# A change to a kernel

A Trainium2 kernel in raw Bass. Each change is traced through the code before it is run; then its result is given, and at the end why.

## The inputs

From the reference program:

~~~python
D_MODEL = 1024
BATCH = 1
SEQ = 512
DEPTH = 1
DEC_BATCH = 1
DEC_SEQ = 512
PAST_LEN = 128
RET_HEADS = 4
RET_DK = 128
RET_DV = 256
RET_CHUNK = 128
ATT_GROUPS = ((128, 1), (512, 4), (2048, 16))
ATT_HEADS_PER_GROUP = 8
ATT_HEADS = ATT_HEADS_PER_GROUP * len(ATT_GROUPS)
ATT_DH = 64
N_EXPERTS = 16
EC_CAPACITY_FACTOR = 2
EXPERT_HIDDEN = 2048
ROPE_THETA = 10000.0
EPS = 1e-6
N_BRANCHES = 2
RQ = RET_HEADS * RET_DK
RV = RET_HEADS * RET_DV
AQ = ATT_HEADS * ATT_DH
A_OUT = ATT_HEADS_PER_GROUP * ATT_DH
IN_COLS = 2 * RQ + 2 * RV + 3 * AQ + N_BRANCHES * D_MODEL
kernel_name = "hybrid_retention_dilated_attn_ec_moe_encoder"
_drawn_inputs = setup_inputs
def setup_inputs(seed: int = 0) -> dict:
    key = jax.random.key(seed)
    ks = jax.random.split(key, 20)
    f32 = jnp.float32
    def nrm(k, shape, scale):
        return jax.random.normal(k, shape, f32) * scale
    base_decay = jnp.log(1.0 - 2.0 ** (-5.0 - jnp.arange(RET_HEADS, dtype=f32)))
    return {
        "x_prompt": nrm(ks[0], (BATCH, SEQ, D_MODEL), 1.0),
        "x_sample": nrm(ks[1], (DEC_BATCH, DEC_SEQ, D_MODEL), 1.0),
        "norm_mix": 1.0 + nrm(ks[2], (DEPTH, D_MODEL), 0.02),
        "w_in": nrm(ks[3], (DEPTH, D_MODEL, IN_COLS), D_MODEL ** -0.5),
        "ret_log_decay_fwd": base_decay[None] * jnp.exp(nrm(ks[4], (DEPTH, RET_HEADS), 0.1)),
        "ret_log_decay_bwd": base_decay[None] * jnp.exp(nrm(ks[5], (DEPTH, RET_HEADS), 0.1)),
        "ret_norm": 1.0 + nrm(ks[6], (DEPTH, RV), 0.02),
        "w_ret_out": nrm(ks[7], (DEPTH, RV, D_MODEL), RV ** -0.5),
        "w_att_out": nrm(ks[8], (DEPTH, A_OUT, D_MODEL), A_OUT ** -0.5),
        "w_out": nrm(ks[9], (DEPTH, D_MODEL, D_MODEL), D_MODEL ** -0.5),
        "norm_ffn": 1.0 + nrm(ks[10], (DEPTH, D_MODEL), 0.02),
        "w_router": nrm(ks[11], (DEPTH, D_MODEL, N_EXPERTS), D_MODEL ** -0.5),
        "w_exp_gate": nrm(ks[12], (DEPTH, N_EXPERTS, D_MODEL, EXPERT_HIDDEN), D_MODEL ** -0.5),
        "w_exp_up": nrm(ks[13], (DEPTH, N_EXPERTS, D_MODEL, EXPERT_HIDDEN), D_MODEL ** -0.5),
        "w_exp_down": nrm(ks[14], (DEPTH, N_EXPERTS, EXPERT_HIDDEN, D_MODEL), EXPERT_HIDDEN ** -0.5),
        "norm_final": 1.0 + nrm(ks[15], (D_MODEL,), 0.02),
    }
def setup_inputs(seed=0):
    import zlib
    import numpy as np
    out = dict(_drawn_inputs(seed))
    spreads = {}
    factors = {'norm_mix': 3.18, 'ret_norm': 4.974, 'norm_ffn': 3.349, 'norm_final': 2.857}
    for name, (base, spread) in spreads.items():
        noise = np.random.default_rng([zlib.crc32(name.encode()), seed]).standard_normal(out[name].shape)
        drawn = base * np.exp(spread * noise) if base else spread * noise
        out[name] = __import__('jax').numpy.asarray(drawn.astype(out[name].dtype))
    for name, factor in factors.items():
        out[name] = (out[name] * factor).astype(out[name].dtype)
    return out
~~~

## The kernel

This version passes the check below. Parts that the changes do not touch are left out, as marked.

~~~python
from contextlib import ExitStack, contextmanager
import numpy as np
import concourse.bass as bass
from concourse import mybir
F32 = mybir.dt.float32
F32R = mybir.dt.float32r
BF16 = mybir.dt.bfloat16
F16 = mybir.dt.float16
U32 = mybir.dt.uint32
ALU = mybir.AluOpType
ACT = mybir.ActivationFunctionType
AXX = mybir.AxisListType.X
P = 128
D = 1024
KC = D // P
T = 512
NB = 2
NT = T // P
RH, RDK, RDV = 4, 128, 256
NG, HG, DH = 3, 8, 64
# ... lines 21 to 23 left out
RES = 4
WIN0 = 64
BLOCK = P // RES
# ... lines 27 to 34 left out
PIECES = ((0, 3), (3, 6), (6, 8))
HALVES = ((0, 4), (4, 8))
# ... lines 37 to 45 left out
OPENING = ((0, 2), (2, 5), (5, 8))
BEGUN = 5
NORM2_PLACE = (0, 3, 1, 2)
WARM_START, WARM_FIRST, WARM_GATHER, WARM_SPLIT, WARM_NORM = 3, 1, 6, 2, 4
WARM_ROUNDS = {1: 1, 2: 1, 3: 1, 4: 1, 5: 1, 6: 1, 7: 1}
MK = 2
MN = 1024
# ... lines 53 to 56 left out
START = 1
# ... lines 58 to 60 left out
    def n(self, more=0):
        return self.items + (self.k + more)
# ... lines 63 to 84 left out
def head_schedule():
# ... lines 86 to 88 left out
    for word in order.split():
# ... lines 90 to 92 left out
        kind, u, i = tiles.pop(0)
# ... lines 94 to 123 left out
def opening_schedule(follows):
    if not follows:
        first = [("Z", WARM_START), ("X", 0), ("F", 0), ("H", 0), ("Z", WARM_FIRST), ("F", 1), ("Q", 2, 0),
# ... lines 127 to 130 left out
    first = [("H", 0), ("Y", 3), ("L", 1), ("Q", 2, 0), ("M", 3), ("H", 1), ("P", 2, 0), ("W", 0), ("N", 2),
# ... lines 132 to 156 left out
def hybrid_encoder(nc, x, w_a, w_b, w_c, w_ca, w_d, w_router, gain_c, gain_rows, decays, norm_final,
# ... lines 158 to 160 left out
    with ctx:
        base = 16512
        cursor = [base]
        def put(name, shape, dt, at=None):
# ... lines 165 to 238 left out
        rot = [put(f"rot{i}", [P, T], F32)[0] for i in range(2)]
        crossed = [put(f"crossed{i}", [P, T], F32)[0] for i in range(2)]
# ... lines 241 to 325 left out
        bank = [ctx.enter_context(nc.psum_tensor(f"bank{i}", [P, 2, 512], F32)) for i in range(4)]
        ps_proj, ps_tr, ps_sc, ps_out = bank
        logits = [a[:, k, 0:NE] for a in (ps_sc, ps_out) for k in range(2)]
        ps_g, ps_t, ps_u, ps_d = bank
        def sem(name):
            return ctx.enter_context(nc.semaphore(name))
# ... lines 332 to 341 left out
        s_proj = sem("tile_projected")
        s_pair_hi = sem("first_group_rotated_hi")
        s_pair_lo = sem("first_group_rotated_lo")
        s_turned_hi = sem("retention_rotated_hi")
        s_turned_lo = sem("retention_rotated_lo")
        s_first_half = sem("values_and_gates_half_projected")
        s_proj_free = [sem(f"projection_read{i}") for i in range(2)]
# ... lines 349 to 363 left out
        s_vlo = sem("retention_values_rests")
        s_xms = sem("token_mean_square_ready")
        s_xstd = sem("token_deviation_ready")
        s_ms = sem("mean_square_ready")
        s_bias = sem("half_mean_square_scaled")
        s_std = sem("deviation_ready")
# ... lines 370 to 376 stand in the diff
        s_swish = sem("retention_gate_ready")
        s_rvar = sem("retention_inverse_variance")
        s_rrstd = sem("retention_rstd")
        s_rn = sem("retention_normalised")
        s_sm = sem("masked_scores")
        s_same = sem("row_matching_ready")
# ... lines 383 to 428 left out
        s_stored = [sem(f"result_stored{i}") for i in range(2)]
        s_row = sem("last_rows_summed")
        s_rowsq = sem("last_rows_mean_square")
        s_rowvar = sem("last_rows_inverse_variance")
        s_rowrstd = sem("last_rows_rstd")
        s_rowout = sem("last_rows_normalised")
        s_rowgain = sem("last_rows_gained")
        s_rows_stored = sem("last_rows_stored")
        s_apart_sp, s_apart_dve, s_apart_pool, s_apart_pe = (
            sem(f"apart_{n}") for n in ("sync", "vector", "gpsimd", "tensor"))
        n_tables = 6
        primed = [*s_wlo, s_proj, s_rope, *s_tr_free, s_lo, *s_proj_free, s_out,
                  *s_out_free, *s_sc_free, s_sm, s_merged, s_scaled, s_added_seen]
        def apart(eng, spacer):
            eng.sem_inc(spacer, 1)
        def mixer_tallies():
            return {"w": Tally(2), "proj": Tally(2), "tr": Tally(2), "sc": Tally(2), "out": Tally(2),
                    "turn": Tally(2), "ret": Tally(), "score": Tally(2),
                    "step": Tally(2), "mix": Tally(), "hi": Tally(), "lo": Tally(),
                    "link": Tally(), "piece": Tally(), "half": Tally(), "first": Tally(), "pair": Tally(), "turned": Tally(),
                    "cut": Tally(), "swap": Tally(), "raw0": Tally(), "raw1": Tally()}
        def some(*names):
            return {k: v for k, v in mixer_tallies().items() if k in names}
# ... lines 452 to 456 left out
        def natural(i):
            return slice(i * P, (i + 1) * P)
        def head_rows(a):
            return slice(DH * a, DH * (a + 1))
# ... lines 461 to 463 left out
        def tile_read(eng, proj):
            eng.wait_ge(s_proj_free[proj.slot], START + proj.lap + 1)
# ... lines 466 to 486 left out
        def kept_rows(r):
            row = RES * P
# ... lines 489 to 491 left out
        def _(sp):
            t = some("w", "proj", "out", "swap")
            w = t["w"]
            def load_unit(src, size):
                sp.wait_ge(s_wlo[w.slot], START + w.lap)
                sp.dma_start(w_raw[w.slot][:, 0:size], src).then_inc(s_wraw[w.slot], 16)
                w.k += 1
            def shift_values():
# ... lines 500 to 504 left out
                sp.wait_ge(s_kept, t["swap"].n() * 16 + 16)
# ... lines 506 to 532 left out
            def load_first_unit(part):
                if part == 0:
                    sp.wait_ge(s_wlo[w.slot], START + w.lap)
                lo, hi = OPENING[part]
# ... lines 537 to 546 left out
            for b in range(NB):
# ... lines 548 to 557 left out
                if b == 0:
                    for dst, src in ((mask0[:, :], mask0_c),
                                     (mask12[:, :], mask12_c), (dist[:, :], dist_c), (gain[:, :], gain_c),
                                     (decay_all[:, :, :], decays), (router[:, :, :], w_router)):
                        sp.dma_start(dst, src).then_inc(s_tables, 16)
                load_pair(0, 1)
                sp.wait_ge(s_proj, START + b * PER_BATCH["proj"])
# ... lines 565 to 580 left out
                sp.wait_ge(s_proj, done + GATES_DONE)
# ... lines 582 to 584 left out
                sp.wait_ge(s_proj, done + ATT_OUT_DONE)
# ... lines 586 to 591 left out
                if b < NB - 1:
                    sp.wait_ge(s_proj, done + COLUMNS_DONE)
                    apart(sp, s_apart_sp)
                    load_tokens(b + 1, range(NT))
            sp.wait_ge(s_proj, START + NB * PER_BATCH["proj"])
# ... lines 597 to 612 left out
            def load_down(e, f):
                for j in range(4):
                    row = MN * f + MK * P * j
# ... lines 616 to 636 left out
        @block.gpsimd
        def _(pool):
            for each in primed:
                pool.sem_inc(each, START)
            t = some("turn", "proj", "w", "piece")
            turn, proj, w, piece = t["turn"], t["proj"], t["w"], t["piece"]
            def add_rotation(u, g, opening=0):
                if opening and u == 0 and g > 0:
                    pool.wait_ge(s_store_n[g + 1], 16 * opening)
                tile_read(pool, proj)
                pool.tensor_tensor(rotated(u, g, turn), rot[turn.slot][:, :], crossed[turn.slot][:, :],
                                   ALU.add).then_inc(s_rope, 1)
                turn.k += 1
                proj.k += 1
            def split_piece(size, part):
                lo, hi = PIECES[part]
                cols = slice(size // 8 * lo, size // 8 * hi)
                piece.k += 1
                pool.wait_ge(s_whi, piece.n())
                apart(pool, s_apart_pool)
                ins = pool.tensor_tensor(w_lo[w.slot][:, cols], w_raw[w.slot][:, cols],
                                         w_hi[w.slot][:, cols].bitcast(F32), ALU.subtract)
                if hi == 8:
                    ins.then_inc(s_wlo[w.slot], 1)
                    w.k += 1
            def run(schedule, sizes=None, opening=0):
                sizes = list(sizes) if sizes else None
                for what, *arg in schedule:
# ... lines 665 to 668 left out
                    if what == "W" and sizes is None:
# ... lines 670 to 769 left out
        def _(pe):
            t = some("w", "proj", "tr", "sc", "out", "turn", "ret", "step", "half", "turned", "pair", "cut", "swap")
            w, proj, tr, sc, outs = t["w"], t["proj"], t["tr"], t["sc"], t["out"]
            def project_values(part, i):
# ... lines 774 to 776 left out
                if part == 0 and i < 2:
                    pe.wait_ge(s_proj_free[tile.slot], START + tile.lap)
# ... lines 779 to 786 left out
                if part == 1:
                    last.then_inc(s_proj, 1)
# ... lines 789 to 791 left out
            def project(tokens, opening=None, begin=0, end=None):
                wh, wl = (by_group(a[w.slot][:, :]) for a in (w_hi, w_lo))
                if begin == 0:
                    pe.wait_ge(s_proj_free[proj.slot], START + proj.lap)
# ... lines 796 to 804 left out
                if end is None:
                    last.then_inc(s_proj, 1)
                    proj.k += 1
            def project_pair(wh, wl):
                pe.wait_ge(s_proj_free[proj.slot], START + proj.lap)
# ... lines 810 to 813 left out
                last.then_inc(s_proj, 1)
                proj.k += 1
                t["turn"].k += 1
            def project_out(half, i, mixed):
                pe.wait_ge(s_proj_free[proj.slot], START + proj.lap)
# ... lines 819 to 830 left out
                last.then_inc(s_proj, 1)
                proj.k += 1
            def project_turned(chunks, hi, lo, cc, ready=None, halves=False, begin=0, end=None, later=0):
# ... lines 834 to 838 left out
                if begin == 0:
                    pe.wait_ge(s_proj_free[tile.slot], START + tile.lap)
# ... lines 841 to 851 left out
                if end is None:
                    last.then_inc(s_proj, 1)
# ... lines 854 to 865 left out
            def attention_step(what, arg):
# ... lines 867 to 869 left out
                elif what == "S":
                    i = arg[0]
                    if i == 0:
                        pe.wait_ge(s_pair_lo, t["pair"].n())
                        pe.wait_ge(s_rope, scored[0])
# ... lines 875 to 887 left out
                elif what == "I":
                    pe.wait_ge(s_same, 1)
                    all_read(pe, s_sc_free, sc)
                    pe.wait_ge(s_spread, t["swap"].n(1))
# ... lines 892 to 904 left out
                elif what == "V":
                    all_read(pe, s_tr_free, tr)
                    all_read(pe, s_out_free, outs)
                    pe.wait_ge(s_shifted, t["swap"].n() * 16 * RES)
# ... lines 909 to 922 left out
            def retention_step(what, arg, split):
                ret, cut = t["ret"], t["cut"]
                if what == "K":
                    j = arg[0]
                    pe.wait_ge(s_turned_lo, t["turned"].n())
                    pe.wait_ge(s_sc_free[sc.slot], START + sc.lap)
# ... lines 929 to 933 left out
                elif what == "O":
                    i = arg[0]
                    if i == 0:
                        all_read(pe, s_sc_free, sc)
                        pe.wait_ge(s_swish, ret.n(1))
# ... lines 939 to 951 left out
                elif what == "A":
                    c = arg[0]
                    pe.wait_ge(s_rn, ret.n(1))
# ... lines 955 to 961 left out
            turned, operand, begun, scored = {}, {}, {}, [0]
# ... lines 963 to 1179 left out
            keep_busy(WARM_SPLIT, ps_proj[:, 0, :])
            operand_ready(1)
            gate_cols(True)
            up_cols()
            with rolled(pe, NE - 1, mt, {"unit": 24, "slot": 24, "tr": 6, "step": 2}) as e:
                expert(e, False)
            expert(NE - 1, True)
        @block.scalar
        def _(act):
            t = some("w", "proj", "tr", "sc", "out", "turn", "ret", "score", "mix", "hi", "first", "turned", "swap",
                     "raw0", "raw1")
            w, proj, tr, sc, outs = t["w"], t["proj"], t["tr"], t["sc"], t["out"]
            began, spun = [0], {}
            def loaded(transfers):
                raw = t[("raw0", "raw1")[w.slot]]
                raw.k += transfers
                act.wait_ge(s_wraw[w.slot], 16 * raw.n())
            def split_unit(size, part=None):
                lo, hi = (0, 8) if part is None else part if part in HALVES else PIECES[part]
                cols = slice(size // 8 * lo, size // 8 * hi)
                if lo == 0:
                    loaded(NG if size == KC * NBC else 1)
                act.wait_ge(s_proj, START + began[0])
                act.activation(w_hi[w.slot][:, cols], w_raw[w.slot][:, cols], ACT.Copy)\
                    .then_inc(s_whi, 1)
                if hi == 8:
                    w.k += 1
            def split_out(n):
                loaded(1)
                act.wait_ge(s_proj, START + began[0])
                act.activation(out_hi[n], shaped(w_raw[w.slot], n), ACT.Copy).then_inc(s_whi, 1)
                w.k += 1
            def operand_hi(dst, src, scale=1.0):
                act.activation(dst, src, ACT.Copy, scale=scale).then_inc(s_hi, 1)
                t["hi"].k += 1
# ... lines 1215 to 1232 stand in the diff
                if mixed:
                    for each in s_store_x:
                        act.wait_ge(each, 16 * b)
            def attention_step(what, arg, opening=0):
                score = t["score"]
                if what == "R":
                    u, i = arg
                    slot, count = spun.pop((u, i))
                    src = rot[slot][:, :]
                    act.wait_ge(s_rope, START + count)
                    if u is None:
                        t["turned"].k += 1
                        act.activation(rqk_hi[:, i, :], src, ACT.Copy).then_inc(s_turned_hi, 1)
                    elif u == 0:
                        if opening:
                            stored(opening, (0,), False)
                        act.activation(qk_t[0][:, 0, :].rearrange("p (i r q) -> p r i q", i=NT, r=RES),
                                       src.rearrange("p (r i q) -> p r i q", i=NT, r=RES), ACT.Copy)\
                            .then_inc(s_pair_hi, 1)
                    else:
                        act.activation(qk_t[0][:, 1, :], src, ACT.Copy).then_inc(s_pair_hi, 1)
                elif what == "S":
                    i = arg[0]
                    sc.k += 2
                    act.wait_ge(s_sm, START + score.n(1))
                    for side, scores in enumerate((near, wide)):
                        for a in range(2):
                            last = act.activation(scores[:, i, a, :], scores[:, i, a, :], ACT.Exp,
                                                  bias=stats[:, 0, 0, side, i, a:a + 1], scale=DH ** -0.5,
                                                  accum_out=stats[:, 0, 1, side, i, a:a + 1])
                    last.then_inc(s_exp, 1)
                    score.k += 1
                elif what == "I":
                    t["swap"].k += 1
                    act.wait_ge(s_gap, t["swap"].n())
                    act.activation(share[:, :, :], gap[:, :, :], ACT.Exp).then_inc(s_share, 1)
                elif what == "T":
                    act.wait_ge(s_tr, tr.n(1))
                    act.activation(near[:, arg[0], :, :], ps_tr[:, tr.slot, :].rearrange("p (a n) -> p a n", a=2),
                                   ACT.Copy).then_inc(s_tr_free[tr.slot], 1)
# ... lines 1273 to 1277 left out
            def retention_step(what, arg):
                ret = t["ret"]
                if what == "G":
                    act.wait_ge(s_dexp, ret.n(1))
# ... lines 1282 to 1286 left out
                elif what == "O":
                    i = arg[0]
                    act.wait_ge(s_gated, ret.n() * NT + (i + 1))
# ... lines 1290 to 1292 left out
                    if i == NT - 1:
                        act.wait_ge(s_rvar, ret.n(1))
# ... lines 1295 to 1299 left out
                elif what == "h":
                    two = slice(2 * arg[0], 2 * arg[0] + 2)
                    all_read(act, s_sc_free, sc)
                    act.activation(sd_hi[:, two, :], sd[:, two, :], ACT.Copy).then_inc(s_sdhi, 1)
                elif what == "v":
                    act.wait_ge(s_sc, sc.n())
                    act.activation(v_hi[:, :, :], v_r, ACT.Copy).then_inc(s_vhi, 1)
            scratch = norm2[:, NORM2_PLACE[NT - 1], :]
            def seam_step(what, arg, b):
# ... lines 1309 to 1339 left out
                elif what == "F":
                    lo, hi = OPENING[i]
# ... lines 1342 to 1345 left out
                    act.wait_ge(s_proj, START + began[0])
                    act.activation(by_group(w_hi[w.slot][:, :])[:, :, lo:hi, :],
                                   by_group(w_raw[w.slot][:, :])[:, :, lo:hi, :], ACT.Copy).then_inc(s_whi, 1)
# ... lines 1349 to 1358 left out
                elif what == "N":
# ... lines 1360 to 1362 left out
                    act.activation(norm2_t[:, 0:4, :], ps_tr[:, tr.slot, :].rearrange("p (c n) -> p c n", c=4),
                                   ACT.Copy).then_inc(s_tr_free[tr.slot], 1)
# ... lines 1365 to 1371 left out
            def run(schedule, kind, sizes, b=None):
                sizes = list(sizes)
                for what, *arg in schedule:
                    if what in "XFHYMNLEB" and kind == "open":
                        seam_step(what, arg, b - 1)
                    elif what == "W":
                        split_unit(sizes[0], arg[0])
                        if arg[0] == len(PIECES) - 1:
                            sizes.pop(0)
# ... lines 1381 to 1387 stand in the diff
                            began[0] = proj.n()
                        if kind == "head" and (u, i) == (2, 0):
                            act.wait_ge(s_first_half, t["first"].n(1))
                            t["first"].k += 1
                        if kind != "head":
                            if i == 0:
                                act.wait_ge(s_shifted, t["swap"].n() * 16 * RES)
                                act.wait_ge(s_out, START + outs.n())
                            if kind == "open" and b > 0 and i == 0:
                                stored(b, (1,), True)
                            projected(v_a[:, :, i, :], ps_proj[:, proj.slot, 0:NBC].rearrange("p (g n) -> p g n", g=NG))
                        elif u == 1:
                            continue
                        else:
                            if i == 0:
                                act.wait_ge(s_tr, tr.n())
                            sums = (ps_proj, ps_out)[i // 2][:, proj.slot, :]
                            projected(v_g[:, :, i, :], sums.rearrange("p (u n) -> p u n", u=2))
                        proj.k += 1
                    elif what in "RSITUV":
                        attention_step(what, arg, b if kind == "open" else 0)
# ... lines 1409 to 1413 left out
            for b in range(NB):
# ... lines 1415 to 1417 left out
                if b == 0:
                    act.wait_ge(s_tables, 16 * n_tables)
                    act.activation(same[:, :], mask0[:, 3 * WIN * RES:], ACT.Copy).then_inc(s_same, 1)
# ... lines 1421 to 1424 left out
                def mixed_his(first):
                    for cc in range(COLS):
                        act.wait_ge(s_merged, START + t["mix"].n(1))
# ... lines 1428 to 1440 left out
                def first_column():
                    act.wait_ge(s_sc, sc.n())
# ... lines 1443 to 1476 left out
                def next_column(n, last=None):
                    for what, u, cc in column_schedule(False):
                        if cc == 0:
                            began[0] = proj.n()
                        if u == 0:
                            act.wait_ge(s_mixed, t["mix"].n(cc + 1 - COLS))
                        if u < 2:
                            act.wait_ge(s_proj, START + proj.n(1))
                            act.activation(gates[:, u, cc, :], ps_proj[:, proj.slot, :], ACT.Sigmoid)\
                                .then_inc(s_proj_free[proj.slot], 1)
# ... lines 1487 to 1522 left out
            def expert(e):
# ... lines 1524 to 1540 left out
                act.activation(gate_now[:, 0:1], m_gate[:, bass.ds(e, 1)], ACT.Copy).then_inc(s_gnow, 1)
# ... lines 1542 to 1555 left out
            def last_expert():
# ... lines 1557 to 1565 left out
                for half, dst in enumerate((xs_hi[:, 0:KC // 2, :], xs_whole)):
                    act.wait_ge(s_mtr, mtr.n(1))
                    act.activation(dst, ps_t[:, half, :], ACT.Copy).then_inc(s_thi, 1)
                    mtr.k += 1
                act.wait_ge(s_scaled, START + NE - 1)
                act.activation(gate_now[:, 0:1], m_gate[:, NE - 1:NE], ACT.Copy).then_inc(s_gnow, 1)
# ... lines 1572 to 1584 left out
                for half, sums in enumerate((row_first, row_ms)):
                    act.wait_ge(s_row, half + 1)
                    act.wait_ge(s_ysq, NB * NT)
                    cols = slice(512 * half, 512 * (half + 1))
# ... lines 1589 to 1593 left out
                act.activation(hid[:, 512:1024], hid[:, 512:1024], ACT.Copy, scale=row_ms).then_inc(s_rowout, 1)
# ... lines 1595 to 1602 left out
            per = {"raw": 24, "slot": 24, "unit": 24, "done": 24, "tr": 6, "step": 2}
            with rolled(act, NE - 1, mt, per) as e:
                expert(e)
            last_expert()
        @block.vector
        def _(dve):
            t = some("w", "piece", "proj", "tr", "sc", "out", "turn", "ret", "score", "step", "hi", "lo",
                     "link", "mix", "turned", "pair", "cut", "swap")
            w, proj, tr, sc, outs, link = t["w"], t["proj"], t["tr"], t["sc"], t["out"], t["link"]
            spun, rests = {}, {}
            def then(ins):
                ins.then_inc(s_link, 1)
                link.k += 1
                dve.wait_ge(s_link, link.n())
            def split_unit(size, part=None):
                lo, hi = (0, 8) if part is None else part if part in HALVES else PIECES[part]
                cols = slice(size // 8 * lo, size // 8 * hi)
                dve.wait_ge(s_whi, t["piece"].n(1))
                ins = dve.tensor_tensor(w_lo[w.slot][:, cols], w_raw[w.slot][:, cols],
                                        w_hi[w.slot][:, cols].bitcast(F32), ALU.subtract)
                t["piece"].k += 1
                if hi == 8:
# ... lines 1625 to 1630 left out
                dve.tensor_tensor(out_lo[n], shaped(w_raw[w.slot], n), out_hi[n].bitcast(F32), ALU.subtract)\
                    .then_inc(s_wlo[w.slot], 1)
                t["piece"].k += 1
                w.k += 1
            def inverse(dst, src, width):
                then(dve.tensor_scalar(dst, src, 1.0 / width, EPS, ALU.mult, ALU.add))
                return dve.reciprocal(dst, dst)
            def rotate(u, i):
# ... lines 1639 to 1647 stand in the diff
                turn.k += 1
                proj.k += 1
            def share_step():
                dve.wait_ge(s_exp, t["score"].n())
                for side in range(2):
                    own = stats[:, 0, :, 1 - side, :, :].rearrange("p k i a -> p k (i a)")
                    last = dve.tensor_tensor(spread[:, :, :, side, :], own.unsqueeze(1).to_broadcast([P, NT, 2, 8]),
                                             group[:, :].unsqueeze(2).unsqueeze(3).to_broadcast([P, NT, 2, 8]), ALU.mult)
                last.then_inc(s_spread, 1)
                t["swap"].k += 1
                dve.wait_ge(s_swapped, t["swap"].n())
                then(dve.tensor_tensor(picked.rearrange("p (m i a) -> p m i a", i=NT, a=2),
                                       ps_sc[:, 0, 0:P].rearrange("p (m i a) -> p m i a", i=NT, a=2),
                                       group[:, :].unsqueeze(1).unsqueeze(3).to_broadcast([P, 16, NT, 2]), ALU.mult))
# ... lines 1662 to 1668 left out
                dve.wait_ge(s_share, t["swap"].n())
                then(dve.tensor_tensor(gap[:, :, :], share[:, :, :], sums, ALU.mult))
                then(dve.tensor_tensor(total[:, :], gap[:, 0, :], gap[:, 1, :], ALU.add))
                then(dve.reciprocal(total[:, :], total[:, :]))
                then(dve.tensor_tensor(factor[:, :, :, :].rearrange("p s g a -> p (s g a)"), share[:, 0, :], total[:, :],
                                       ALU.mult))
                for i in range(NT):
                    for side, scores in enumerate((near, wide)):
                        for a in range(2):
                            last = dve.tensor_scalar(scores[:, i, a, :], scores[:, i, a, :],
                                                     factor[:, side, i, a:a + 1], None, ALU.mult)
# ... lines 1680 to 1684 left out
            def attention_step(what, arg, att_head):
                score = t["score"]
                if what == "R" and arg[0] is None:
                    u, i = arg
                    slot = spun.pop((u, i))
                    dve.wait_ge(s_turned_hi, t["turned"].n(1))
                    dve.tensor_tensor(rqk_lo[:, i, :], rot[slot][:, :], rqk_hi[:, i, :].bitcast(F32),
                                      ALU.subtract).then_inc(s_turned_lo, 1)
                    t["turned"].k += 1
                    rests[slot] = (s_turned_lo, t["turned"].n())
                elif what == "R":
                    u, i = arg
                    slot = spun.pop((u, i))
                    src = rot[slot][:, :]
                    dve.wait_ge(s_pair_hi, t["pair"].n(1))
                    if u == 0:
                        blocks = [a.rearrange("p (i r q) -> p r i q", i=NT, r=RES) for a in (q_lo[:, :], qk_t[0][:, 0, :])]
                        dve.tensor_tensor(blocks[0], src.rearrange("p (r i q) -> p r i q", i=NT, r=RES),
                                          blocks[1].bitcast(F32), ALU.subtract).then_inc(s_pair_lo, 1)
                    else:
                        dve.tensor_tensor(k_lo[:, :], src, qk_t[0][:, 1, :].bitcast(F32), ALU.subtract)\
                            .then_inc(s_pair_lo, 1)
                    t["pair"].k += 1
                    rests[slot] = (s_pair_lo, t["pair"].n())
                elif what == "S":
                    i = arg[0]
                    if i == 0:
                        dve.wait_ge(s_out, START + outs.n())
                    dve.wait_ge(s_sm, START + score.n())
                    for a in range(2):
                        dve.wait_ge(s_sc, sc.n(1))
                        apart(dve, s_apart_dve)
                        at = 2 * P * ((0, 1, 1, 2)[i])
                        dve.tensor_tensor_reduce(
                            out=near[:, i, a, :], in0=ps_sc[:, sc.slot, 0:2 * P], in1=mask0[:, at:at + 2 * P],
                            scale=1.0, scalar=-3.0e38, op0=ALU.add, op1=ALU.max, accum_out=top[:, i, 0, a:a + 1])
                        dve.tensor_tensor_reduce(
                            out=wide[:, i, a, :], in0=ps_sc[:, sc.slot, 2 * P:4 * P], in1=mask12[:, :],
                            scale=1.0, scalar=-3.0e38, op0=ALU.add, op1=ALU.max, accum_out=top[:, i, 1, a:a + 1])\
                            .then_inc(s_sc_free[sc.slot], 1)
                        sc.k += 1
                    all_read(dve, s_sc_free, sc)
                    dve.tensor_scalar(stats[:, 0, 0, :, i, :], top[:, i, :, :], -DH ** -0.5, None, ALU.mult)\
                        .then_inc(s_sm, 1)
                    score.k += 1
# ... lines 1730 to 1745 left out
            def retention_step(what, arg, ret_head):
                ret = t["ret"]
                if what == "G":
# ... lines 1749 to 1751 left out
                    dve.scalar_tensor_tensor(decay[:, :], dist[:, :], decay_cur[:, 1:2], decay[:, :],
                                             ALU.mult, ALU.add).then_inc(s_dexp, 1)
                elif what == "K":
                    j = arg[0]
                    if j == 0:
                        dve.wait_ge(s_decay, ret.n(1))
                    dve.wait_ge(s_sc, sc.n(1))
                    at = P * (NT - 1 - j)
                    dve.scalar_tensor_tensor(sd[:, j, :], ps_sc[:, sc.slot, :], RDK ** -0.5,
                                             decay[:, at:at + T], ALU.mult, ALU.mult)\
                        .then_inc(s_sc_free[sc.slot], 1)
                    sc.k += 1
                elif what == "O":
                    i = arg[0]
                    if i == 0:
                        dve.wait_ge(s_swish, ret.n(1))
                    dve.wait_ge(s_out, START + outs.n(1))
                    dve.tensor_tensor(swish[:, i, :], ps_out[:, outs.slot, 0:RDV], swish[:, i, :],
                                      ALU.mult).then_inc(s_gated, 1)
                    outs.k += 1
                    if i == NT - 1:
                        all_read(dve, s_out_free, outs)
                        inverse(ret_inv, ret_ms, RDV).then_inc(s_rvar, 1)
                        dve.wait_ge(s_rrstd, ret.n(1))
# ... lines 1776 to 1797 left out
            def seam_step(what, arg, b):
                i = arg[-1]
                if what == "X":
# ... lines 1801 to 1805 left out
                    dve.scalar_tensor_tensor(xt[:, i, :], xt[:, i, :], x_rstd[:, i:i + 1], gain_row[:, :],
                                             ALU.mult, ALU.mult).then_inc(s_xn, 1)
                elif what == "D":
# ... lines 1809 to 1812 left out
                    else:
                        dve.wait_ge(s_ms, 2 * b * NT + i + 1)
                        dve.tensor_scalar(half_bias[:, i:i + 1], half_ms[:, i:i + 1], 1.0 / D, EPS,
                                          ALU.mult, ALU.add).then_inc(s_bias, 1)
                    dve.wait_ge(s_proj, START + proj.n(1))
                    dve.tensor_tensor(xr2[:, i, cols], ps_proj[:, proj.slot, :], xr[:, i, cols], ALU.add)\
                        .then_inc(s_proj_free[proj.slot], 1)
# ... lines 1820 to 1822 left out
                elif what == "F":
                    t["piece"].k += 1
                    last = i == len(OPENING) - 1
                    raw, hi, lo = (by_group(a[w.slot][:, :])[:, :, slice(*OPENING[i]), :] for a in (w_raw, w_hi, w_lo))
# ... lines 1827 to 1838 left out
                elif what == "M":
# ... lines 1840 to 1843 left out
                    for half in range(2):
                        cols = slice(T * half, T * (half + 1))
                        dve.scalar_tensor_tensor(norm2[:, NORM2_PLACE[i], cols], xr2[:, i, cols], rstd[:, i:i + 1],
                                                 gain_ffn[:, cols], ALU.mult, ALU.mult).then_inc(s_n2, 1)
# ... lines 1848 to 1862 left out
                elif what == "B":
                    dve.wait_ge(s_tr, tr.n(1))
                    for half in range(2):
                        row = 64 * half + 32 * b
# ... lines 1867 to 1895 left out
            def operand_lo(dst, src, hi, scale=None):
                dve.wait_ge(s_hi, t["hi"].n(1))
# ... lines 1898 to 1908 left out
            for b in range(NB):
# ... lines 1910 to 1919 left out
                def gated(u, cc):
                    dve.wait_ge(s_proj, START + proj.n(1))
                    dve.wait_ge(s_proj_free[proj.slot], START + proj.lap)
                    g = gates[:, 1 if u == 3 else 0, cc, :]
                    dve.tensor_tensor(g, ps_proj[:, proj.slot, :], g, ALU.mult)\
                        .then_inc(s_proj_free[proj.slot], 1)
# ... lines 1926 to 1930 left out
                def mixed_los(first):
                    for cc in range(COLS):
                        operand_lo(mixed_lo[:, bass.ds(first + cc, 1), :], gates[:, 0, cc:cc + 1, :],
                                   mixed_hi[:, bass.ds(first + cc, 1), :]).then_inc(s_mixed, 1)
# ... lines 1935 to 2052 left out
            def transposed_lo(hi, lo, halves=2):
                for half in range(halves):
                    dve.wait_ge(s_thi, mtr.n(1))
                    dve.tensor_tensor(part(lo, half), ps_t[:, half, :].rearrange("p (c n) -> p c n", c=4),
                                      part(hi, half).bitcast(F32), ALU.subtract).then_inc(s_tlo, 1)
# ... lines 2058 to 2083 left out
            def result(i):
                dve.wait_ge(s_yrstd, i // 2 + 1)
                dve.scalar_tensor_tensor(y_tile[i][:, :], y_tile[i][:, :], y_ms[:, i:i + 1],
                                         final_gain[:, :], ALU.mult, ALU.mult).then_inc(s_yout, 1)
            def last_expert():
# ... lines 2089 to 2113 left out
                for half in range(2):
                    cols = slice(512 * half, 512 * (half + 1))
                    dve.wait_ge(s_used, UNITS - 1 + half)
                    dve.scalar_tensor_tensor(hid[:, cols], ps_d[:, half, :], gate_now[:, 0:1], xs[:, cols],
                                             ALU.mult, ALU.add).then_inc(s_row, 1)
# ... lines 2119 to 2127 left out
                dve.tensor_scalar(hid[:, 0:512], hid[:, 0:512], row_ms, None, ALU.mult).then_inc(s_rowout, 1)
# ... lines 2129 to 2144 left out
def rope_tables():
    f = np.float32
    ret_inv = f(1.0) / np.power(f(10000.0), np.linspace(0.0, 1.0, RDK // 2, dtype=f))
    att_inv = np.power(10000.0, -np.arange(0, DH, 2) / DH).astype(f)
    t = np.arange(T)
    token = (RES * (t % P) + t // P).astype(f)
    out = []
    for inv in (ret_inv, att_inv):
# ... lines 2153 to 2159 stand in the diff
    row, col = np.arange(P)[:, None], np.arange(P)[None, :]
    j, r = row % BLOCK, row // BLOCK
    r_key, q_key = np.arange(RES)[None, :, None], np.arange(WIN)[None, None, :]
    near = []
    for ahead in (0, BLOCK // 2, WIN - BLOCK):
        gap = RES * (q_key - ahead - j[:, :, None]) + r_key - r[:, :, None]
        near.append(np.where(np.abs(gap) <= WIN0, 0.0, MASKED).reshape(P, RES, 2, BLOCK).transpose(0, 2, 1, 3)
                    .reshape(P, RES * WIN))
    first = np.concatenate(near + [np.where(row % BLOCK == col % BLOCK, 1.0, 0.0)], axis=1)
    gap = col - row
    second = np.where(np.concatenate([np.abs(gap) <= WIN0, gap % RES == 0], axis=1), 0.0, MASKED)
    return first.astype(mybir.dt.np(BF16)), second.astype(mybir.dt.np(BF16))
def distances():
    q, k = np.arange(P)[:, None, None], np.arange(P)[None, None, :]
    shift = np.arange(-(RES - 1), RES)[None, :, None]
    d = (RES * (k - q) + shift).reshape(P, 7 * P)
    return d.astype(np.float16)
def units(w):
    n, rows, cols = w.shape
    return np.ascontiguousarray(w.reshape(n, rows // P, P, cols).transpose(0, 2, 1, 3).reshape(n, P, -1))
# ... lines 2180 to 2229 left out
~~~

## The check

Each version is built for the chip and then run in the instruction-level simulator with its race detector on. The run must end, and the outputs must be finite and agree with the reference within bounds. A version can fail by a data race, a semaphore race, a deadlock, NaN or inf, wrong values, a read of memory that it has not written, or a refusal by the build. The simulator fills memory that was never written with NaN and refuses most reads of bytes that still belong to an earlier tile.

## Change 1, to the kernel above

~~~diff
--- before.py
+++ after.py
@@ -370,7 +370,6 @@
         s_xn = sem("tile_normalised")
         s_hi = sem("operand_hi")
         s_lo = sem("operand_lo")
-        s_crossed = sem("projection_halves_crossed")
         s_rope = sem("rotated")
         s_dexp = sem("decay_exponents")
         s_decay = sem("decays_ready")
@@ -1215,18 +1214,6 @@
             def projected(dst, src):
                 act.wait_ge(s_proj, START + proj.n(1))
                 act.activation(dst, src, ACT.Copy).then_inc(s_proj_free[proj.slot], 1)
-            def cross(u, i):
-                turn, width = t["turn"], DH // 2 if u is not None else RDK // 2
-                act.wait_ge(s_proj, START + proj.n(1))
-                act.wait_ge(s_rope, START + turn.n(-1))
-                for at in range(0, P, 2 * width):
-                    low, high = slice(at, at + width), slice(at + width, at + 2 * width)
-                    act.activation(crossed[turn.slot][low, :], ps_proj[high, proj.slot, :], ACT.Copy)
-                    last = act.activation(crossed[turn.slot][high, :], ps_proj[low, proj.slot, :], ACT.Copy)
-                last.then_inc(s_crossed, 1)
-                turn.k += 1
-                spun[u, i] = (1 - turn.slot, turn.n())
-                proj.k += 1
             def stored(b, norms, mixed):
                 for i in norms:
                     act.wait_ge(s_store_n[i], 16 * b)
@@ -1381,7 +1368,10 @@
                     elif what == "u":
                         began[0] = proj.n()
                     elif what == "J":
-                        cross(None if kind == "head" else arg[0], arg[1])
+                        turn = t["turn"]
+                        spun[None if kind == "head" else arg[0], arg[1]] = (turn.slot, turn.n(1))
+                        turn.k += 1
+                        proj.k += 1
                     elif what == "P":
                         u, i = arg
                         if i == 0:
@@ -1639,9 +1629,12 @@
                 turn, table = t["turn"], rope_r if u is None else rope_a
                 if turn.slot in rests:
                     dve.wait_ge(*rests.pop(turn.slot))
+                dve.wait_ge(s_proj, START + proj.n(1))
                 dve.wait_ge(s_rope, START + turn.n(-1))
-                dve.wait_ge(s_crossed, turn.n(1))
-                dve.tensor_tensor(crossed[turn.slot][:, :], crossed[turn.slot][:, :], table[:, 1, :], ALU.mult)
+                width = DH // 2 if u is not None else RDK // 2
+                for at in range(0, P, width):
+                    dst, src = slice(at, at + width), slice(at ^ width, (at ^ width) + width)
+                    dve.tensor_tensor(crossed[turn.slot][dst, :], ps_proj[src, proj.slot, :], table[src, 1, :], ALU.mult)
                 dve.tensor_tensor(rot[turn.slot][:, :], ps_proj[:, proj.slot, :], table[:, 0, :], ALU.mult)\
                     .then_inc(s_proj_free[proj.slot], 1)
                 spun[u, i] = turn.slot
@@ -2153,7 +2146,7 @@
         half = len(inv)
         row = np.arange(P)
         angle = (token[None, :] * inv[row % half][:, None]).astype(np.float64)
-        sign = np.where(row // half % 2 == 0, -1.0, 1.0)[:, None]
+        sign = np.where(row // half % 2 == 0, 1.0, -1.0)[:, None]
         out.append(np.stack([np.cos(angle), sign * np.sin(angle)], axis=1).astype(f))
     return out
 def masks():
~~~

### Trace

1. Hunks in order.
   - Semaphore `s_crossed` is dropped.
   - ACT loses `cross`, with its waits on `s_proj` and `s_rope`, its writes of `crossed[slot]` and its increment of `s_crossed`.
   - ACT's "J" branch now only records `spun` and advances `turn` and `proj`.
   - DVE's `rotate` waits on `s_proj`, then does 2 or 4 partition-shifted multiplies from `ps_proj` and `table[src, 1, :]` into `crossed[dst]`.
   - `rope_tables` flips the sign of the sine rows.

2. Names. `primed` does not list `s_crossed`, and its printed increment and its printed wait are both removed. ACT's `some(...)` includes "turn" and "proj", so the inlined lines find their tallies.

3. Does `spun` on ACT carry the same pair?
   - Before, `turn.k += 1` came first and the entry was `(1 - turn.slot, turn.n())`. For turn 0 that is slot 0, count 1; for turn 1, slot 1, count 2.
   - Now the entry is `(turn.slot, turn.n(1))` before the increment: slot 0, count 1; slot 1, count 2; turn 7 gives slot 1, count 8.
   - The key is the same, and "R" still waits `s_rope, START + count`. Equal on every trip.

4. Slices of the new multiplies.
   - Retention has width 64 and `at` in 0, 64. dst 0:64 takes src 64:128, and dst 64:128 takes src 0:64.
   - Attention has width 32 and `at` in 0, 32, 64, 96. The sources are 32:64, 0:32, 96:128 and 64:96. Each 64-row head swaps its own halves, and all 128 rows of `crossed` are written.
   - The old code copied low from high and high from low inside each block of `2 * width`, which is the same permutation.

5. Is the sign right, now that the table is read at the source row?
   - Old: the low dst row used `table[low, 1]` with sign -1, giving -sin times the high projection. New: the low dst row reads `table[high, 1]`. There `row // half % 2` is 1, and `np.where(... == 0, 1.0, -1.0)` gives -1.
   - Old high dst: +1. New: it reads `table[low, 1]`, which is +1.
   - The angle depends on `row % half`, equal for partner rows, e.g. rows 5 and 37 with half 32, or 5 and 69 with half 64. The cosine plane has no sign. Both tables come from one loop, so both flip, and `rotate` is the only printed consumer of `rope_r` and `rope_a`. The products are identical.

6. Are the operands legal for DVE?
   - in0 is PSUM, in1 is SBUF and the output is SBUF. The PSUM section of the Trainium skill allows at most one tensor input from PSUM, and there is one.
   - Starts are 0, 32, 64 and 96 for 32 rows, and 0 and 64 for 64 rows. Shapes are `[width, 512]` on all three operands, fp32, with dim 0 alone choosing partitions.
   - The VectorE section warns of a hang and a build refusal when two SBUF inputs start in different quadrants. Here only `table[src, 1, :]` is in SBUF, so `is_A` is false for these instructions. The output may start in another quadrant; in that model this only makes an instruction held.

7. Is the projection complete before DVE reads it? The new line `dve.wait_ge(s_proj, START + proj.n(1))` precedes the loop.
   - First rotated tile: `START + 5` is 6, one from Pool's priming and five from PE.
   - Could PE's increment stand in for the priming? PE first waits on `s_proj_free[...]` at START, and in `primed` `s_proj` is listed before `*s_proj_free`, so Pool primes it earlier. No.
   - Is DVE's tally a full count? `gated` and the seam's "D" use the same `START + proj.n(1)` on this engine, and `rotate` still advances `proj.k` by one per tile. The target keeps that convention.

8. Can PE overwrite the bank while a shifted multiply still reads it?
   - `s_proj_free[proj.slot]` is incremented only by the `rot` multiply, issued after the shifted ones. The Trainium skill calls the VectorE queue strict FIFO and says a DVE op does not start until the pipe empties when it is held. The VectorE section adds that an op that is not held starts earlier, so the order of the reads needs the FIFO.
   - All these instructions stream 512 columns from the same bank. The earlier ones began first in a single in-order datapath, so their reads precede the completion of the `rot` multiply. No operand of that multiply is an output of the earlier ones, so no DVE read-after-write arises. The old in-place multiply of `crossed` is gone.
   - ACT no longer reads this tile at all. That removes a pair of engines from the bank; PE's next tile goes to the other `slot`.

9. Can Pool read `crossed` too early? `add_rotation` calls `tile_read`, which waits `s_proj_free[slot] >= START + lap + 1`. That increment comes from the `rot` multiply, behind every `crossed` write on the same FIFO. The writes are to SBUF by an earlier instruction of the same engine; the old multiply into `crossed` was published by this one increment as well. Now up to four disjoint writes precede it, the last directly before it. They drain through the same pipe before the incrementing instruction completes.

10. Is `crossed[slot]` free when DVE writes it? The wait is `s_rope >= START + turn.n(-1)`.
    - Turn 0: at least START - 1, trivially true, and nothing was read before.
    - Turn 2: at least START + 1, so Pool's add of turn 0 (slot 0) is done. Turn 3 needs the add of turn 1.
    - The wait stands before the loop. ACT's early write into this buffer is gone, leaving DVE the only writer.

11. Is `rot[slot]` still protected from its readers? `rests.pop(turn.slot)` waits for `s_turned_lo` or `s_pair_lo`. Those increments come from DVE's "R", which first waited for ACT's `s_turned_hi` or `s_pair_hi`. Both "R" readers of the old contents, on ACT and on DVE, are covered without `s_crossed`.

12. What did ACT gain from its removed waits that later ACT work might need?
    - "R" overwrites `qk_t[0]` or `rqk_hi`, last read by PE. Its `s_rope` wait implies Pool's add, then DVE's multiply, then PE's projection, and PE's matmuls complete in program order, so older scores are done.
    - "W" has its own `s_proj` wait on `began[0]` and a raw-load wait. "S" waits on `s_sm`, "T" on `s_tr`, "I" on `s_gap` and "h" on `s_sc_free`. `projected` waits on `s_proj` for its own tile.

13. What did DVE gain through `s_crossed` from earlier ACT work?
    - `near` and `wide` are rewritten in "S" after `s_out`, beyond PE's last read, and `share_step` waits on `s_exp`. `gap` is followed by the `s_share` wait. `swish` in "O" waits on `s_swish`, and its later use on `s_rrstd`.
    - The rests of `sd` and the values sit in left-out lines, though semaphores `s_sdhi` and `s_vhi` exist for them. The wait for the rope tables' load is also left out. ACT never read those tables, so nothing printed ties that wait to ACT.

14. Can the `s_proj_free` counts mix engines?
    - In the head, tiles i=2,3 live in `ps_out` and ACT increments the same two semaphores twice each. PE's next tile in a slot waits `START + lap`, which includes both.
    - DVE's rotation increment follows `s_proj` for that next tile, so it cannot come before ACT's. The direct `s_proj` wait supplies the order `s_crossed` used to carry.

15. Can a cycle form? DVE's wait on ACT became a wait on PE, which ACT had already required. ACT waits for less than before, and the remaining waits keep their places. No new edge closes a loop.

16. Weighing. No fault appears in the values, operand rules, buffer reuse or counts. The riskiest new access is DVE's shifted read of `ps_proj[src, proj.slot, :]`. It is opened by `dve.wait_ge(s_proj, START + proj.n(1))` and closed by the `s_proj_free` increment on the following `rot` multiply. What remains is an ordering in a left-out line that leaned on `s_crossed`. The forecast is a pass.

Verdict before the run: it passes the check (chance of passing: 88 in 100).

### Result

The version passed the check. It also gave the right result on a Trainium2 chip.

## Why change 1 passed

A near version failed with a semaphore race:

~~~text
SemaphoreRace: Activation (I-6461) increments semaphore 154:projection_halves_crossed from 64 to 80 and is not ordered after DVE (I-8416)'s wait for it >= 64, which can be met by Activation (I-6452) (incremented it to 16), Activation (I-6453) (incremented it to 32), Activation (I-6454) (incremented it to 48), Activation (I-6455) (incremented it to 64) and also by Activation (I-6453) (incremented it to 32), Activation (I-6454) (incremented it to 48), Activation (I-6455) (incremented it to 64) and this update: on hardware the wait may pass after either.
~~~

From that version to this one (the hunks that bear on the fault; 10 others are left out):

~~~diff
--- before.py
+++ after.py
@@ -371,6 +371,4 @@
         s_hi = sem("operand_hi")
         s_lo = sem("operand_lo")
-        s_rope_x = sem("rotation_products")
-        s_crossed = sem("projection_halves_crossed")
         s_rope = sem("rotated")
         s_dexp = sem("decay_exponents")
@@ -1217,19 +1215,4 @@
                 act.wait_ge(s_proj, START + proj.n(1))
                 act.activation(dst, src, ACT.Copy).then_inc(s_proj_free[proj.slot], 1)
-            def cross(u, i):
-                turn, width = t["turn"], DH // 2 if u is not None else RDK // 2
-                if turn.slot in rests:
-                    act.wait_ge(*rests.pop(turn.slot))
-                act.wait_ge(s_rope, START + turn.n(-1))
-                projected(rot[turn.slot][:, :], ps_proj[:, proj.slot, :])
-                tile_read(act, proj)
-                apart(act, s_apart_act)
-                for at in range(0, P, DH // 2):
-                    partner = at ^ width
-                    act.dma_start(crossed[turn.slot][at:at + DH // 2, :], rot[turn.slot][partner:partner + DH // 2, :])\
-                        .then_inc(s_crossed, 16)
-                turn.k += 1
-                spun[u, i] = (1 - turn.slot, turn.n())
-                proj.k += 1
             def stored(b, norms, mixed):
                 for i in norms:
@@ -1646,8 +1628,14 @@
             def rotate(u, i):
                 turn, table = t["turn"], rope_r if u is None else rope_a
-                dve.wait_ge(s_crossed, turn.n(1) * 16 * P // (DH // 2))
-                dve.tensor_tensor(crossed[turn.slot][:, :], crossed[turn.slot][:, :], table[:, 1, :], ALU.mult)
-                dve.tensor_tensor(rot[turn.slot][:, :], rot[turn.slot][:, :], table[:, 0, :], ALU.mult)\
-                    .then_inc(s_rope_x, 1)
+                if turn.slot in rests:
+                    dve.wait_ge(*rests.pop(turn.slot))
+                dve.wait_ge(s_proj, START + proj.n(1))
+                dve.wait_ge(s_rope, START + turn.n(-1))
+                width = DH // 2 if u is not None else RDK // 2
+                for at in range(0, P, width):
+                    dst, src = slice(at, at + width), slice(at ^ width, (at ^ width) + width)
+                    dve.tensor_tensor(crossed[turn.slot][dst, :], ps_proj[src, proj.slot, :], table[src, 1, :], ALU.mult)
+                dve.tensor_tensor(rot[turn.slot][:, :], ps_proj[:, proj.slot, :], table[:, 0, :], ALU.mult)\
+                    .then_inc(s_proj_free[proj.slot], 1)
                 spun[u, i] = turn.slot
                 turn.k += 1
~~~

The easiest break was the handover of `ps_proj` to the partition-shifted multiplies on DVE. `dve.wait_ge(s_proj, START + proj.n(1))` opens the read. The `s_proj_free` increment on the following `rot` multiply closes it, on the same in-order engine. `dve.wait_ge(s_rope, START + turn.n(-1))` holds back reuse of `crossed[turn.slot]` until Pool has added the tile from two turns before. The values agree because both the sine row and its sign moved to the source row.

The near version shows what the direct read avoids. There `act.dma_start(...).then_inc(s_crossed, 16)` ran four times a turn, and DVE waited for `turn.n(1) * 16 * P // (DH // 2)`, which is 64 on the first turn. ACT's `s_rope` wait let the next turn's DMAs start before that DVE wait was met. The message shows it: 64 can come from I-6452 to I-6455, or from I-6453 to I-6455 plus I-6461. I-6461 is likely the first DMA of the next turn.

The deciding rule is behind the message and the DMA page's advice: a DMA's increment that a wait does not count must be ordered after that wait or after the increments that the wait counts. With no DMA and no `s_crossed`, that wait does not exist. The chip run also gave the right result.

The trace in hindsight. The forecast was right. Steps 7, 8 and 10 decided it: the `s_proj` wait before the shifted reads, the release on the last reader of the bank, and the `s_rope` wait before `crossed` is rewritten. Steps 4 and 5 settled the permutation and the sign. Step 13 rested on left-out lines for the rope tables' load and for the rests of `sd` and the values, and said so. The clean run settles that doubt for the simulator's race detector, and the chip gave the right result. The trace named no second fault.

To carry over. When a cross-engine staging step and its semaphore are removed, check that the consumer now waits on the original producer, that its last read carries the release, and that any table read at shifted rows has its sign moved too. When the staging is done by DMAs, check whether the next turn's increments can meet this turn's wait.
